# A change to a kernel

A Trainium2 kernel in raw Bass. Each change is traced through the code before it is run; then its result is given, and at the end why.

## The inputs

From the reference program:

~~~python
D_MODEL = 2048
BATCH = 1
SEQ = 256
DEPTH = 1
HEAD_DIM = 128
MIX_WIDTH = D_MODEL
N_HEADS_DIFF = MIX_WIDTH // (2 * HEAD_DIM)
N_HEADS_DIL = MIX_WIDTH // (2 * HEAD_DIM)
DIFF_QK_DIM = HEAD_DIM // 2
DIFF_WIDTH = N_HEADS_DIFF * HEAD_DIM
DIL_WIDTH = N_HEADS_DIL * HEAD_DIM
IN_COLS = 3 * DIFF_WIDTH + 3 * DIL_WIDTH
D_FF = 4 * D_MODEL
DILATION_CONFIGS = ((128, 1), (512, 4), (2048, 16))
BLOCK = 128
ROPE_THETA = 10000.0
LN_EPS = 1e-5
SUBLN_EPS = 1e-5
NEG = -1e30
DEEPNORM_ALPHA = (2.0 * DEPTH) ** 0.25
DEEPNORM_BETA = (8.0 * DEPTH) ** -0.25
kernel_name = "hymba_diffattn_dilated_sqrelu_deepnorm"
_drawn_inputs = setup_inputs
def setup_inputs(seed: int = 0) -> dict:
    key = jax.random.key(seed)
    ks = jax.random.split(key, 16)
    f32 = jnp.float32
    x = jax.random.normal(ks[0], (BATCH, SEQ, D_MODEL), f32)
    w_in = jax.random.normal(ks[1], (DEPTH, D_MODEL, IN_COLS), f32) * D_MODEL ** -0.5
    col_scale = jnp.concatenate([
        jnp.ones((2 * DIFF_WIDTH,), f32), jnp.full((DIFF_WIDTH,), DEEPNORM_BETA, f32),
        jnp.ones((2 * DIL_WIDTH,), f32), jnp.full((DIL_WIDTH,), DEEPNORM_BETA, f32)])
    w_in = w_in * col_scale
    lambda_q1 = 0.1 * jax.random.normal(ks[2], (DEPTH, DIFF_QK_DIM), f32)
    lambda_k1 = 0.1 * jax.random.normal(ks[3], (DEPTH, DIFF_QK_DIM), f32)
    lambda_q2 = 0.1 * jax.random.normal(ks[4], (DEPTH, DIFF_QK_DIM), f32)
    lambda_k2 = 0.1 * jax.random.normal(ks[5], (DEPTH, DIFF_QK_DIM), f32)
    subln_g = 1.0 + 0.02 * jax.random.normal(ks[6], (DEPTH, HEAD_DIM), f32)
    w_out = jax.random.normal(ks[7], (DEPTH, MIX_WIDTH, D_MODEL), f32) * (MIX_WIDTH ** -0.5 * DEEPNORM_BETA)
    ln1_g = 1.0 + 0.02 * jax.random.normal(ks[8], (DEPTH, D_MODEL), f32)
    ln1_b = 0.02 * jax.random.normal(ks[9], (DEPTH, D_MODEL), f32)
    w_ff1 = jax.random.normal(ks[10], (DEPTH, D_MODEL, D_FF), f32) * (D_MODEL ** -0.5 * DEEPNORM_BETA)
    w_ff2 = jax.random.normal(ks[11], (DEPTH, D_FF, D_MODEL), f32) * (D_FF ** -0.5 * DEEPNORM_BETA)
    ln2_g = 1.0 + 0.02 * jax.random.normal(ks[12], (DEPTH, D_MODEL), f32)
    ln2_b = 0.02 * jax.random.normal(ks[13], (DEPTH, D_MODEL), f32)
    return {"x": x, "w_in": w_in, "lambda_q1": lambda_q1, "lambda_k1": lambda_k1,
            "lambda_q2": lambda_q2, "lambda_k2": lambda_k2, "subln_g": subln_g,
            "w_out": w_out, "ln1_g": ln1_g, "ln1_b": ln1_b, "w_ff1": w_ff1,
            "w_ff2": w_ff2, "ln2_g": ln2_g, "ln2_b": ln2_b}
def setup_inputs(seed=0):
    import zlib
    import numpy as np
    out = dict(_drawn_inputs(seed))
    spreads = {}
    factors = {'lambda_k2': 6.302,
     'subln_g': 22.287,
     'ln1_g': 7.801,
     'ln1_b': 7.542,
     'ln2_g': 8.483,
     'ln2_b': 8.076}
    for name, (base, spread) in spreads.items():
        noise = np.random.default_rng([zlib.crc32(name.encode()), seed]).standard_normal(out[name].shape)
        drawn = base * np.exp(spread * noise) if base else spread * noise
        out[name] = __import__('jax').numpy.asarray(drawn.astype(out[name].dtype))
    for name, factor in factors.items():
        out[name] = (out[name] * factor).astype(out[name].dtype)
    return out
~~~

## The kernel

This version passes the check below. Parts that the changes do not touch are left out, as marked.

~~~python
import concourse.bass as bass
import numpy as np
from concourse import mybir
P = 128
F32 = mybir.dt.float32
F32R = mybir.dt.float32r
ALU = mybir.AluOpType
ACT = mybir.ActivationFunctionType
AX = mybir.AxisListType
SEQ, D_MODEL, D_FF, HEAD_DIM = 256, 2048, 8192, 128
TT = SEQ // P
HEADS = D_MODEL // HEAD_DIM
N_DIFF = HEADS // 2
HALF_DIM = HEAD_DIM // 2
KT = D_MODEL // P
KT_FF = D_FF // P
NC = 512
CHUNKS = D_MODEL // NC
CHUNKS_FF = D_FF // NC
KU = 2
SLOTS = 4
UPH = KT // KU
GROUPS = 4
PER_GROUP = HEADS // GROUPS
IN_CHUNKS = 3 * GROUPS
U_OUT = UPH * IN_CHUNKS
U_FF1 = U_OUT + UPH * CHUNKS
TPC = NC // P
WARM_UP = 10
SPARE = 2
BY_TOK = SLOTS + SPARE
PIECES = [(tt, c) for tt in range(TT) for c in range(CHUNKS)]
OUT_ORDER = ([(n, k) for n in range(2) for k in range(UPH - 2)]
             + [(n, k) for k in (UPH - 2, UPH - 1) for n in range(2)]
# ... lines 35 to 44 stand in the diff
for group in range(GROUPS):
    pairs = [(which, group, half) for half in range(2) for which in range(2)]
    IN_PLAN += [(2, group, 0)] + pairs if group == 0 else pairs + [(2, group, 0)]
IN_UNITS = [(c, k) for c, (which, group, half) in enumerate(IN_PLAN)
            for k in range(UPH if which == 2 else KT // KQ)]
CHUNK_END = [max(u for u, (c, k) in enumerate(IN_UNITS) if c == i) for i in range(len(IN_PLAN))]
ROPE_CHUNK = [i for i, (which, group, half) in enumerate(IN_PLAN) if which < 2]
VALUE_CHUNK = [i for i, (which, group, half) in enumerate(IN_PLAN) if which == 2]
ROPE_AFTER = [CHUNK_END[i] for i in ROPE_CHUNK]
VALUES_AFTER = [CHUNK_END[i] for i in VALUE_CHUNK]
FF_PARTS = ((0, 7), (7, 16))
FAST_CHUNKS = range(1, CHUNKS_FF - 1)
MIXED = CHUNKS_FF - 2
BLOCKS = [12 if c == MIXED else 11 if c in FAST_CHUNKS else 8 for c in range(CHUNKS_FF)]
HID_AT = [2 * sum(BLOCKS[FF_PARTS[c >= FF_PARTS[0][1]][0]:c]) for c in range(CHUNKS_FF)]
HALF = D_MODEL // 2
FF1_PART = UPH * FF_PARTS[0][1]
def pass_order(part, half):
    tiles = [t for c in range(*FF_PARTS[part]) for t in (TPC * c, TPC * c + 2)]
    fast = [t for t in tiles if t % TPC == 2 and t // TPC in FAST_CHUNKS]
    opens_plain = (part, half) == (1, 0)
    if opens_plain:
        fast.remove(TPC * MIXED + 2)
    plain = [t for t in tiles if t not in fast]
    order = plain[:2] if opens_plain else []
    for t, u in zip(fast, plain[len(order):]):
        order += [(t, True), u]
    order += [t for t in plain if t not in order]
    return [t if isinstance(t, tuple) else (t, False) for t in order]
PASSES = [(part, half) for part in range(2) for half in range(2)]
PAIRS = [(p, t) for p, (part, half) in enumerate(PASSES) for t, fast in pass_order(part, half)]
FAST = [fast for part, half in PASSES for t, fast in pass_order(part, half)]
PASS_START = [min(q for q, (of, t) in enumerate(PAIRS) if of == p) for p in range(len(PASSES))]
PASS_END = [max(q for q, (of, t) in enumerate(PAIRS) if of == p) + 1 for p in range(len(PASSES))]
NTH = [FAST[:q].count(FAST[q]) for q in range(len(PAIRS))]
FAST_END = [FAST[:end].count(True) for end in PASS_END]
# ... lines 81 to 90 left out
LAMBDA_INIT = 0.8 - 0.6
# ... lines 92 to 106 left out
    for at, dim in ((T_ROPE_A, HALF_DIM), (T_ROPE_B, HEAD_DIM)):
# ... lines 108 to 118 left out
    for at, added in ((T_MASK_A, np.where(causal, 0.0, NEG)),
                      (T_MASK_B, np.where(count > 0, np.log(np.maximum(count, 1)), NEG))):
# ... lines 121 to 124 left out
    return slice(0, P) if tt == 0 else slice(P, KEYS)
def hybrid_layer(nc, x, x_turned, w_in, lq1, lk1, lq2, lk2, subln_g, w_out, ln1_g, ln1_b, w_ff1, w_ff2,
                 ln2_g, ln2_b, table, out):
    base = -(-nc.sbuf_base // 64) * 64
    KB = 1024
    def at(name, shape, dtype, offset):
        return nc.alloc_sbuf_tensor_at(name, shape, dtype, offset=base + offset)
    w_raw = at("w_raw", [P, SLOTS, KU * NC], F32, 0)
    w_hi = at("w_hi", [P, SLOTS, KU * NC], F32R, 16 * KB)
    w_lo = at("w_lo", [P, SLOTS, KU * NC], F32R, 32 * KB)
    relu = at("relu", [P, TT, NC], F32, 48 * KB)
    hidden = at("hidden", [P, 12, P], F32, 48 * KB)
    mid = at("mid", [P, 2, NC], F32, 48 * KB)
    small = at("small", [P, 128], F32, 54 * KB)
    ident_t = at("ident_t", [P, P], F32, 54 * KB + 512)
    X0 = 55 * KB
    x1T = at("x1T", [P, KT, 2, SEQ], F32R, X0)
    x1T_hi, x1T_lo = x1T[:, :, 0, :], x1T[:, :, 1, :]
    H0 = X0 + 32 * KB
    hid = at("hid", [P, 97 * KB // 4], F32R, H0)
    zeros = at("zeros", [P, P], F32, H0)
    ln2_gb = at("ln2_gb", [P, 2, D_MODEL], F32, H0)
    mixT_hi = at("mixT_hi", [P, HEADS, SEQ], F32R, H0)
    mixT_lo = at("mixT_lo", [P, HEADS, SEQ], F32R, H0 + 16 * KB)
    xT = at("xT", [P, KT, 2, SEQ], F32R, H0 + 32 * KB)
    xT_hi, xT_lo = xT[:, :, 0, :], xT[:, :, 1, :]
    ln1_gb = at("ln1_gb", [P, 2, D_MODEL], F32, H0 + 64 * KB)
    side_hi = at("side_hi", [P, SLOTS, KU * NC], F32R, H0 + 32 * KB)
    side_lo = at("side_lo", [P, SLOTS, KU * NC], F32R, H0 + 48 * KB)
    side_raw = at("side_raw", [P, SLOTS, KU * NC], F32, H0 + 80 * KB)
    A0 = H0 + 80 * KB
    tables = at("tables", [P, T_COLS - P], F32, A0)
    qk_sum = at("qk_sum", [P, 2, SEQ], F32, A0 + 8 * KB)
    qk_rot = at("qk_rot", [P, 2, SEQ], F32, A0 + 10 * KB)
    qk_cos = at("qk_cos", [P, 2, SEQ], F32, A0 + 12 * KB)
# ... lines 160 to 166 stand in the diff
    E0 = H0 + 121 * KB
    sum_raw = at("sum_raw", [P, 4 * NC], F32, E0)
    sum_lo = at("sum_lo", [P, 4 * NC], F32R, E0)
    sum_hi = at("sum_hi", [P, 4 * NC], F32R, H0 + 97 * KB)
    last_hi = at("last_hi", [P, 4 * NC], F32R, X0 + 20 * KB)
    last_lo = at("last_lo", [P, 4 * NC], F32R, H0 + 16 * KB)
    last_raw = at("last_raw", [P, 4 * NC], F32, H0 + 24 * KB)
    own_hi = [at("own_hi0", [P, 3 * NC], F32R, H0 + 74 * KB), at("own_hi1", [P, 3 * NC], F32R, X0)]
    own_lo = [at("own_lo0", [P, 3 * NC], F32R, H0 + 80 * KB),
              at("own_lo1", [P, 3 * NC], F32R, X0 + 6 * KB)]
    more_raw = [at("more_raw0", [P, 4 * NC], F32, H0 + 89 * KB),
                at("more_raw1", [P, 4 * NC], F32, X0 + 12 * KB)]
    final_probs = at("final_probs", [P, KEYS], F32, 48 * KB)
    probsT = at("probsT", [P, KEYS], F32, 48 * KB + 1536)
    o_sb = at("o_sb", [P, TT, P], F32, 48 * KB + 3072)
    squares = at("squares", [P, TT, P], F32, A0 + 22 * KB)
# ... lines 183 to 189 stand in the diff
    subln_scaled, neg_lam, lam_sum, lam_exp = part(25, 1), part(26, 1), part(28, 2), part(30, 2)
    mean_var, inv_std, var_eps = part(32, 4), part(36, 2), part(38, 2)
    eps_sum = part(42, 2)
    stats = part(48, TT * CHUNKS * 6)
    lam_in = at("lam_in", [P, 4, HALF_DIM], F32, A0 + 23 * KB)
    lam_prod = at("lam_prod", [P, 2, HALF_DIM], F32, H0 + 64 * KB)
    spare_out_hi = at("spare_out_hi", [P, SPARE, KU * NC], F32R, X0 + 16 * KB)
    spare_lo = at("spare_lo", [P, SPARE, KU * NC], F32R, X0 + 24 * KB)
    def bank(name, first, count):
        return nc.alloc_psum_tensor(name, [P, count, NC], F32)
    low_ps, high_ps = bank("low_ps", 0, 2 * TT), bank("high_ps", 4, 2 * TT)
    proj_ps = [low_ps[:, 0:TT, :], low_ps[:, TT:2 * TT, :]]
    acc_ps = proj_ps[0]
    scores_ps = high_ps[:, 0:2, :]
    turn_ps, out_ps = high_ps[:, 2:3, :], high_ps[:, 3:4, :]
    piece_ps = [scores_ps[:, 0, :], scores_ps[:, 1, :], turn_ps[:, 0, :], out_ps[:, 0, :]]
    sems = {}
    def sem(name):
        sems[name] = nc.alloc_semaphore(name)
        return sems[name]
    w_loaded = [sem(f"w_loaded{s}") for s in range(SLOTS)]
    side_loaded = [sem(f"side_loaded{s}") for s in range(SLOTS)]
    side_rounded, side_split = sem("side_rounded"), sem("side_split")
    half_loaded = [sem(f"half_loaded{k}") for k in range(SLOTS)]
    half_rounded, half_split = sem("half_rounded"), sem("half_split")
    w_rounded, w_split, w_used = sem("w_rounded"), sem("w_split"), sem("w_used")
    ident_loaded, tables_loaded = sem("ident_loaded"), sem("tables_loaded")
    x_loaded = [sem(f"x_loaded{k}") for k in range(UPH)]
    lam_loaded, gb1_loaded, gb2_loaded = sem("lam_loaded"), sem("gb1_loaded"), sem("gb2_loaded")
    lam_mult, lam_summed, lam_exped, lam_ready = (
        sem("lam_mult"), sem("lam_summed"), sem("lam_exped"), sem("lam_ready"))
    powers_ready, zeroed = sem("powers_ready"), sem("zeroed")
    y1_loaded, x_rounded, x_split = sem("y1_loaded"), sem("x_rounded"), sem("x_split")
    turned, turn_rounded, turn_split = sem("turned"), sem("turn_rounded"), sem("turn_split")
    proj_done, v_copied = sem("proj_done"), sem("v_copied")
# ... lines 225 to 230 left out
    pv_done, squared = sem("pv_done"), sem("squared")
    mean_ready, root_ready, scale_ready = sem("mean_ready"), sem("root_ready"), sem("scale_ready")
    o_ready, o_turned = sem("o_ready"), sem("o_turned")
    mix_rounded, mix_split = sem("mix_rounded"), sem("mix_split")
# ... lines 235 to 278 left out
    def maps_of(h):
        return 2 if h < N_DIFF else 1
    def in_chunk(i):
        g, part = i // 3, i % 3
        return 6 * (g // 2) + 2 * part + g % 2
# ... lines 284 to 298 left out
    def sync_program(sp):
# ... lines 300 to 308 left out
        for u in range(UPH, U_OUT):
            load_in_unit(sp, u)
            if u in X_AT:
                cols = slice(X_AT.index(u) * KU * P, (X_AT.index(u) + 1) * KU * P)
# ... lines 313 to 347 left out
        for i, (tt, cols) in enumerate(LAST_PIECES):
# ... lines 349 to 360 left out
    def load_pair(sp, q):
        p, t = PAIRS[q]
        part, half = PASSES[p]
        if q == 0:
            sp.wait_ge(w_used, U_FF1 + UPH)
        elif q == LAST:
            sp.wait_ge(fast_used, 3 * (FAST_END[2] + LAST_AFTER))
            sp.wait_ge(plain_used, PLAIN_END[2] + LAST_AFTER)
        elif q in (1, 2, PART_END, PART_END + 1):
            sp.wait_ge(w_split, U_FF1 + UPH * FF_PARTS[part][1] - (2 if q in (1, PART_END) else 0))
        elif q == PART_END + 2:
            sp.wait_ge(plain_split, 2 * PLAIN_END[1])
        elif q == PART_END + 5:
            sp.wait_ge(w_used, U_FF1 + UPH * CHUNKS_FF)
        elif FAST[q - 3]:
# ... lines 376 to 381 left out
    def tensor_program(pe):
        def warm_up(count):
            for _ in range(count):
                pe.matmul(proj_ps[1][:, 0, 0:P], zeros[:, :], zeros[:, :], start=True, stop=True)
# ... lines 386 to 409 left out
        def products(u, k, left_hi, left_lo, acc, cols, kts, free=None, tok_done=None, tts=(0, 1),
# ... lines 411 to 415 left out
            for tt in tts:
                if free is not None and k == 0:
                    free(tt)
                slot = u % SLOTS if isinstance(u, int) else k % SLOTS
                ins = half_products(k, home or (w_hi, w_lo, slot), left_hi, left_lo, acc, cols,
                                    kts, tt)
                if tt == TT - 1:
                    ins.then_inc(w_used, 1)
                elif tok_done is not None and KU * (k + 1) == kts:
                    ins.then_inc(tok_done, 1)
        def tok_by_tok(unit, first, count, inside=None):
            for tt in range(TT):
                for k in range(first, first + count):
                    unit(k, tts=(tt,))
                    if inside and (tt, k) in inside:
                        inside[tt, k]()
        def score(h):
            if h == 0:
                pe.wait_ge(ident_loaded, 16)
            g, j = h // PER_GROUP, h % PER_GROUP
            pe.wait_ge(roped, 4 * g + 2 * (j // 2) + 2)
            width = P // maps_of(h)
            for m in range(maps_of(h)):
                rows = slice(m * width, (m + 1) * width)
                for tt in range(TT):
                    ins = pe.matmul(scores_ps[:, m, keys_of(tt)],
                                    qT[rows, g % 2, j, tt * P:(tt + 1) * P],
                                    kT[rows, g % 2, j, 0:(tt + 1) * P], start=True, stop=True)
            ins.then_inc(scores_done, 1)
        def turn_probs(h):
            pe.wait_ge(combined, h + 1)
            if h:
                pe.wait_ge(probsT_copied, h)
            for b in range(3):
                ins = pe.transpose(turn_ps[:, 0, b * P:(b + 1) * P],
                                   final_probs[:, b * P:(b + 1) * P], ident_t[:, :])
            ins.then_inc(probs_turned, 1)
        def weigh_values(h):
# ... lines 454 to 471 stand in the diff
            ins.then_inc(o_turned, 1)
        def between_units(u):
            if u in OUTPUT_AT:
                turn_output(OUTPUT_AT.index(u))
            if u in VALUES_AT:
                weigh_values(VALUES_AT.index(u))
            if u in PROBS_AT:
                turn_probs(PROBS_AT.index(u))
            if u in SCORE_AT:
                score(SCORE_AT.index(u))
        def qk_products(u, k, banks):
            pe.wait_ge(w_split, u + 1)
            slot = u % SLOTS
            for b in range(2):
                for kk in range(KQ):
                    t = KQ * k + kk
                    cols = slice(kk * 2 * P + b * P, kk * 2 * P + (b + 1) * P)
                    def of_hi():
                        return pe.matmul(banks[:, b, :], w_hi[:, slot, cols],
                                         xT[:, t, :, :].rearrange("p h t -> p (h t)"),
                                         start=(t == 0), stop=(t == KT - 1))
                    def of_lo():
                        return pe.matmul(banks[:, b, 0:SEQ], w_lo[:, slot, cols], xT[:, t, 0, :],
                                         start=False, stop=False)
                    if t == 0:
                        of_hi()
                        of_lo()
                    else:
                        of_lo()
                        ins = of_hi()
            ins.then_inc(w_used, 1)
        def first_unit(k):
            for kk in range(KU):
                t, cols = KU * k + kk, slice(kk * NC, (kk + 1) * NC)
                pe.wait_ge(x_rounded, k + 1)
                pe.wait_ge((half_rounded, w_rounded)[kk], k + 1)
                for tt in range(TT):
                    pe.matmul(proj_ps[0][:, tt, :], xT_hi[:, t, tt * P:(tt + 1) * P],
                              w_hi[:, k, cols], start=(t == 0), stop=False)
                pe.wait_ge(x_split, k + 1)
                for tt in range(TT):
                    pe.matmul(proj_ps[0][:, tt, :], xT_lo[:, t, tt * P:(tt + 1) * P],
                              w_hi[:, k, cols], start=False, stop=False)
                pe.wait_ge((half_split, w_split)[kk], k + 1)
                for tt in range(TT):
                    ins = pe.matmul(proj_ps[0][:, tt, :], xT_hi[:, t, tt * P:(tt + 1) * P],
                                    w_lo[:, k, cols], start=False, stop=False)
            ins.then_inc(w_used, 1)
        def in_unit(u):
            c, k = IN_UNITS[u]
            if k == 0 and c >= 2:
                if c - 2 in VALUE_CHUNK:
                    pe.wait_ge(v_copied, VALUE_CHUNK.index(c - 2) + 1)
                else:
                    pe.wait_ge(qk_summed, ROPE_CHUNK.index(c - 2) + 1)
# ... lines 527 to 531 left out
            if IN_PLAN[c][0] == 2:
                products(u, k, lambda t: xT_hi[:, t, :], lambda t: xT_lo[:, t, :], proj_ps[c % 2], NC,
                         KT)
            else:
                qk_products(u, k, proj_ps[c % 2])
# ... lines 537 to 541 left out
        def out_unit(i, tts=(0, 1)):
            n, k = OUT_ORDER[i]
            def free(tt):
                if n == 0:
                    pe.wait_ge(qk_summed, 4 * GROUPS)
                elif n == 1:
                    pe.wait_ge(v_copied, GROUPS)
                else:
                    pe.wait_ge(y1_summed, TT * (n - 2) + tt + 1)
            if n < 2:
                pe.wait_ge(mix_split, KU * (k + 1))
            spare = i >= UPH * CHUNKS - SPARE
            products(U_OUT + i, k, lambda t: mixT_hi[:, t, :], lambda t: mixT_lo[:, t, :],
                     proj_ps[n % 2], NC, KT, free, out_done, tts,
# ... lines 556 to 559 left out
        after = {(1, UPH - 4): 0, (1, UPH - 2): 1}
        tok_by_tok(lambda k, tts: out_unit(UPH * (CHUNKS - 1) + k, tts), UPH - BY_TOK, BY_TOK,
                   {when: lambda i=i: transpose_piece(i) for when, i in after.items()})
        def first_ff1_unit(k, tts=(0, 1)):
            def free(tt):
                pe.wait_ge(y1_summed, TT * (CHUNKS - 2) + tt + 1)
            for tt in tts:
                pe.wait_ge(turn_split, PIECES.index((tt, KU * k // TPC)) + 1)
# ... lines 568 to 577 left out
        def hidden_unit(i, k, banks):
            if k == 0 and i > 1:
                if i == 2:
                    pe.wait_ge(hid_split, 1)
                elif i == FF_PARTS[1][0]:
                    pe.wait_ge(low_drained, 2)
                elif i == FF_PARTS[1][0] + 1:
# ... lines 585 to 624 left out
        def fast_group(q):
            p, t = PAIRS[q]
            part, half = PASSES[p]
# ... lines 628 to 633 left out
            def of_own(n):
                cols = slice(n * NC, (n + 1) * NC)
                return own_hi[part][:, cols], own_lo[part][:, cols]
# ... lines 637 to 682 left out
        after = {(0, 0): 2, (0, 2): 3, (0, 5): 4, (1, 0): 5, (1, 1): 6, (1, 3): 7}
# ... lines 684 to 696 left out
            pair_group(q)
        def tail_products(q, tt, half):
            pe.wait_ge(plain_split, 2 * (NTH[q] + 1))
            for n in range(2):
                ins = plain_products(q, n, tt, half, False, q == len(PAIRS) - 1 and n == 1)
            return ins
        blocks = [(tt, half) for tt in range(TT) for half in range(2)]
        tail = range(len(PAIRS) - TAIL, len(PAIRS))
        for tt, half in blocks[:2]:
            for q in tail[:-1]:
                tail_products(q, tt, half)
        for tt, half in blocks[:2]:
            tail_products(tail[-1], tt, half).then_inc(tail_done, 1)
        for tt, half in blocks[2:]:
            for q in tail:
                ins = tail_products(q, tt, half)
            ins.then_inc(tail_done, 1)
    def scalar_program(act):
        def round_unit(u, slot, lap, back=SLOTS, units=1):
            act.wait_ge(w_loaded[slot], 16 * lap)
            if u >= SLOTS:
                act.wait_ge(w_used, u - (back - 1))
            act.activation(w_hi[:, slot, :], w_raw[:, slot, :], ACT.Copy).then_inc(w_rounded, units)
        def round_spare(n, slot, lap, hi):
            act.wait_ge(w_loaded[slot], 16 * lap)
            act.activation(hi[:, n, :], w_raw[:, slot, :], ACT.Copy).then_inc(w_rounded, 1)
        def step(n):
            round_unit(n + SLOTS, n % SLOTS, n // SLOTS + 2)
        def ahead_mlp(first, k, back=SLOTS, units=1):
            round_unit(first + (k + SLOTS), k % SLOTS, first // SLOTS + (k // SLOTS + 1),
                       back=back, units=units)
        def round_x(i):
            act.wait_ge(x_loaded[i], 16)
            act.activation(xT_hi[:, i * KU:(i + 1) * KU, :], x_raw[:, i * KU:(i + 1) * KU, :],
                           ACT.Copy).then_inc(x_rounded, 1)
# ... lines 732 to 738 stand in the diff
            if r:
                act.wait_ge(roped, r)
            act.activation(qk_sum[:, :, :], proj_ps[i % 2][:, :, SEQ:2 * SEQ], ACT.Copy).then_inc(
                low_copied, 1)
        def rotate(r):
            act.wait_ge(qk_summed, r + 1)
            half = P // maps_of(PER_GROUP * (r // 4)) // 2
            for first in range(0, P, 2 * half):
                for a, b in ((first, first + half), (first + half, first)):
                    ins = act.activation(qk_rot[a:a + half, :, :], qk_sum[b:b + half, :, :], ACT.Copy)
            ins.then_inc(rotated, 1)
        def exponentials(h):
            act.wait_ge(max_found, 2 * h + 2)
            for tt in range(TT):
                for m in range(maps_of(h)):
                    i = 2 * tt + m
                    ins = act.activation(probs[:, m, keys_of(tt)], scores[:, m, keys_of(tt)], ACT.Exp,
                                         bias=neg_max[:, i:i + 1], accum_out=row_sum[:, i:i + 1])
            ins.then_inc(exp_done, 1)
        def copy_probsT(h):
            act.wait_ge(probs_turned, h + 1)
            act.activation(probsT[:, :], turn_ps[:, 0, 0:KEYS], ACT.Copy).then_inc(probsT_copied, 1)
        def square_sums(h):
            act.wait_ge(pv_done, h + 1)
# ... lines 763 to 769 stand in the diff
            act.wait_ge(scale_ready, h + 1)
            for tt in range(TT):
                ins = act.activation(o_sb[:, tt, :], out_ps[:, 0, tt * P:(tt + 1) * P], ACT.Copy,
                                     scale=o_scale[:, tt:tt + 1])
            ins.then_inc(o_ready, 1)
        def round_mix(h):
            if h < N_DIFF:
                act.wait_ge(o_turned, h + 1)
            else:
                act.wait_ge(pv_done, h + 1)
            act.activation(mixT_hi[:, h, :], out_ps[:, 0, SEQ:2 * SEQ], ACT.Copy,
                           scale=subln_scaled if h < N_DIFF else 1.0).then_inc(mix_rounded, 1)
        def attention_before(n):
            if n - 1 in SCORE_AT:
                exponentials(SCORE_AT.index(n - 1))
        def attention_after(n):
            if n in ROPE_AFTER:
                copy_low(ROPE_AFTER.index(n))
            if n - 1 in ROPE_AFTER:
# ... lines 789 to 796 stand in the diff
                h = VALUES_AT.index(n)
                if h < N_DIFF:
# ... lines 799 to 804 stand in the diff
            round_x(k)
            for kk, (loaded, rounded) in enumerate(((half_loaded[k], half_rounded),
                                                    (w_loaded[k], w_rounded))):
                cols = slice(kk * NC, (kk + 1) * NC)
                act.wait_ge(loaded, 16)
                act.activation(w_hi[:, k, cols], w_raw[:, k, cols], ACT.Copy).then_inc(rounded, 1)
        for k in range(SLOTS):
            round_x(SLOTS + k)
            step(k)
        for n in range(SLOTS, U_OUT + UPH * (CHUNKS - 1)):
            if n == UPH + 2:
                act.wait_ge(lam_loaded, 16 * 5)
                act.activation(subln_scaled, subln, ACT.Copy,
                               scale=(1.0 - LAMBDA_INIT) * HEAD_DIM ** 0.5)
                act.wait_ge(lam_summed, 2)
                act.activation(lam_exp, lam_sum, ACT.Exp).then_inc(lam_exped, 1)
            attention_before(n)
            step(n)
            attention_after(n)
        def round_piece(i):
            tt, c = PIECES[i]
            act.wait_ge(turned, i + 1)
            act.activation(x1T_hi[:, c * TPC:(c + 1) * TPC, tt * P:(tt + 1) * P],
                           piece_ps[i % 4].rearrange("p (k t) -> p k t", k=TPC),
                           ACT.Copy).then_inc(turn_rounded, 1)
        last_out = U_OUT + UPH * (CHUNKS - 1)
        def round_side(k):
            act.wait_ge(side_loaded[k], 16)
            act.activation(side_hi[:, k, :], side_raw[:, k, :], ACT.Copy).then_inc(side_rounded, 1)
        step(last_out)
        round_side(0)
        step(last_out + 1)
        for n in range(SPARE):
            round_spare(n, n + SLOTS - SPARE, U_FF1 // SLOTS, spare_out_hi)
        for k in range(1, SLOTS):
            round_side(k)
# ... lines 841 to 851 left out
        def round_first_hidden():
            act.wait_ge(hid_turned, 1)
            act.activation(hid_part(0, False), scores_ps.rearrange("p b n -> p (b n)"),
                           ACT.Copy).then_inc(hid_rounded, 1)
        def copy_low_part(i):
            act.wait_ge(w_used, UPH * i + (U_FF1 + UPH))
            act.wait_ge(hid_split, i)
            act.activation(hidden[:, 0:2 * TPC, :].rearrange("p (k h) t -> p k (h t)", h=TT),
                           banks_of(i)[:, :, SEQ:2 * SEQ], ACT.Copy).then_inc(hid_copied, 1)
        def round_hidden(i):
            act.wait_ge(hid_squared, i + 1)
            act.activation(hid_part(i, False), hidden[:, 0:BLOCKS[i], :].rearrange("p b t -> p (b t)"),
                           ACT.Copy).then_inc(hid_rounded, 1)
        def round_late(n):
# ... lines 866 to 871 left out
            act.activation(w_hi[:, n % SLOTS, :], w_raw[:, slot, :], ACT.Copy).then_inc(w_rounded, 1)
        def round_plain(q):
            n = NTH[q]
            part = PASSES[PAIRS[q][0]][0]
# ... lines 876 to 878 left out
            elif n in (0, 1, PLAIN_END[1], PLAIN_END[1] + 1):
                act.wait_ge(w_used, U_FF1 + UPH * FF_PARTS[part][1] - (2 if n in (0, PLAIN_END[1]) else 0))
            else:
                act.wait_ge(plain_used, n - 1)
            for b in range(2):
                cols = slice(b * HALF, (b + 1) * HALF)
                act.activation(plain_home(n)[0][:, cols], pair_raw(q)[:, cols], ACT.Copy).then_inc(
                    plain_rounded, 1)
        def round_sums(q):
            g = NTH[q]
            act.wait_ge(fast_summed, 3 * g + 1)
            act.activation(sum_hi[:, 0:2 * NC], sum_raw[:, 0:2 * NC], ACT.Copy).then_inc(fast_rounded, 1)
            act.wait_ge(fast_summed, 3 * g + 3)
            act.activation(sum_hi[:, 2 * NC:4 * NC], sum_raw[:, 2 * NC:4 * NC], ACT.Copy).then_inc(
                fast_rounded, 1)
        def round_own(q):
            g, part = NTH[q], PASSES[PAIRS[q][0]][0]
            act.wait_ge(pair_loaded[PAIR_SLOT[q]], 32 * PAIR_LAP[q])
            if part and g == FAST_END[1]:
                act.wait_ge(w_used, U_FF1 + UPH * CHUNKS_FF)
            elif g:
                act.wait_ge(fast_used, 3 * g)
            act.activation(own_hi[part][:, :], pair_raw(q)[:, NC:4 * NC], ACT.Copy).then_inc(
# ... lines 902 to 908 left out
        def copy_first(p):
# ... lines 910 to 912 left out
            act.activation(mid[:, 0, :], low_ps[:, 0, :], ACT.Copy).then_inc(first_copied, 1)
# ... lines 914 to 959 left out
    def vector_program(dve):
# ... lines 961 to 969 left out
            split_unit(first + (k + SLOTS), k % SLOTS, units)
        def split_x(i):
            dve.wait_ge(x_rounded, i + 1)
            hi, lo = (t[:, i * KU:(i + 1) * KU, :] for t in (xT_hi, xT_lo))
            dve.tensor_tensor(lo, x_raw[:, i * KU:(i + 1) * KU, :], hi.bitcast(F32),
                              ALU.subtract).then_inc(x_split, 1)
        def rope_table(r, n):
            t0 = (T_ROPE_A if r // 4 < GROUPS // 2 else T_ROPE_B) - P + n * SEQ
            return tables[:, t0:t0 + SEQ].unsqueeze(1).to_broadcast([P, 2, SEQ])
        def sum_qk(r):
            dve.wait_ge(low_copied, r + 1)
            dve.tensor_tensor(qk_sum[:, :, :], proj_ps[ROPE_CHUNK[r] % 2][:, :, 0:SEQ],
                              qk_sum[:, :, :], ALU.add).then_inc(qk_summed, 1)
            dve.wait_ge(qk_summed, r + 1)
            dve.tensor_tensor(qk_cos[:, :, :], qk_sum[:, :, :], rope_table(r, 0),
                              ALU.mult).then_inc(rope_terms, 1)
        def rope(r):
            dve.wait_ge(rotated, r + 1)
            dve.tensor_tensor(qk_rot[:, :, :], qk_rot[:, :, :], rope_table(r, 1),
                              ALU.mult).then_inc(rope_terms, 1)
            dve.wait_ge(rope_terms, 2 * r + 2)
            group, half = r // 4, r // 2 % 2
            dst = (qT, kT)[r % 2][:, group % 2, 2 * half:2 * half + 2, :]
            dve.tensor_tensor(dst, qk_cos[:, :, :], qk_rot[:, :, :], ALU.add).then_inc(roped, 1)
        def mask_and_max(h):
            maps = maps_of(h)
            t0 = (T_MASK_A if maps == 2 else T_MASK_B) - P
            mask = tables[:, t0:t0 + KEYS].unsqueeze(1).to_broadcast([P, maps, KEYS])
            scale = float((P // maps) ** -0.5)
            dve.wait_ge(scores_done, h + 1)
            dve.scalar_tensor_tensor(out=scores[:, 0:maps, :], in0=scores_ps[:, 0:maps, 0:KEYS],
                                     scalar=scale, in1=mask, op0=ALU.mult,
                                     op1=ALU.add).then_inc(masked, 1)
            dve.wait_ge(masked, h + 1)
            for tt in range(TT):
# ... lines 1005 to 1020 stand in the diff
                    ins = dve.tensor_scalar(final_probs[:, keys_of(tt)], probs[:, 0, keys_of(tt)],
                                            inv_sum[:, 2 * tt:2 * tt + 1], None, ALU.mult)
                ins.then_inc(combined, 1)
                return
            dve.scalar_tensor_tensor(out=diff_scale, in0=row_sum[:, 0:4:2], scalar=neg_lam,
                                     in1=inv_sum[:, 1:4:2], op0=ALU.mult,
                                     op1=ALU.mult).then_inc(diff_scaled, 1)
            dve.wait_ge(diff_scaled, h + 1)
            for tt in range(TT):
                ins = dve.scalar_tensor_tensor(
                    out=final_probs[:, keys_of(tt)], in0=probs[:, 1, keys_of(tt)],
                    scalar=diff_scale[:, tt:tt + 1], in1=probs[:, 0, keys_of(tt)],
                    op0=ALU.mult, op1=ALU.add)
            ins.then_inc(combined, 1)
        def split_mix(h):
            dve.wait_ge(mix_rounded, h + 1)
            src, hi, lo = out_ps[:, 0, SEQ:2 * SEQ], mixT_hi[:, h, :].bitcast(F32), mixT_lo[:, h, :]
            if h < N_DIFF:
                dve.scalar_tensor_tensor(out=lo, in0=src, scalar=subln_scaled, in1=hi, op0=ALU.mult,
                                         op1=ALU.subtract).then_inc(mix_split, 1)
            else:
                dve.tensor_tensor(lo, src, hi, ALU.subtract).then_inc(mix_split, 1)
        def attention_before(n):
            if n in SCORE_AT:
                mask_and_max(SCORE_AT.index(n))
            if n - 1 in SCORE_AT:
                invert_sums(SCORE_AT.index(n - 1))
                combine(SCORE_AT.index(n - 1))
        def attention_after(n):
            if n in ROPE_AFTER:
                sum_qk(ROPE_AFTER.index(n))
            if n - 1 in ROPE_AFTER:
                rope(ROPE_AFTER.index(n - 1))
            if n in OUTPUT_AT:
                split_mix(OUTPUT_AT.index(n))
            if n in VALUES_AT and VALUES_AT.index(n) >= N_DIFF:
                split_mix(VALUES_AT.index(n))
# ... lines 1058 to 1071 left out
        def lam_sums():
            dve.wait_ge(lam_loaded, 16 * 5)
            for n in range(2):
                dve.tensor_tensor(lam_prod[:, n, :], lam_in[:, 2 * n, :], lam_in[:, 2 * n + 1, :],
                                  ALU.mult).then_inc(lam_mult, 1)
# ... lines 1077 to 1097 left out
        def add_residual(n, y, acc, tok_done, end, summed, tts=(0, 1)):
            if y is y1:
                dve.wait_ge(y1_loaded, 16 * UPH)
            for tt in tts:
# ... lines 1102 to 1106 left out
                dve.scalar_tensor_tensor(out=y[:, tt, cols], in0=y[:, tt, cols], scalar=ALPHA,
                                         in1=acc[:, tt, :], op0=ALU.mult,
# ... lines 1109 to 1118 left out
        def centre(norm, tt, cols, y, gb):
            dve.wait_ge(moments, TT * norm + tt + 1)
            dve.scalar_tensor_tensor(out=y[:, tt, cols], in0=y[:, tt, cols],
                                     scalar=mean_var[:, 2 * tt:2 * tt + 1], in1=gb[:, 0, cols],
                                     op0=ALU.subtract, op1=ALU.mult).then_inc(centred, 1)
        def finish_norm(norm, count, tt, cols, y, gb, ready):
            dve.wait_ge(centred, count)
            dve.wait_ge(std_ready, TT * norm + tt + 1)
            dve.scalar_tensor_tensor(out=y[:, tt, cols], in0=y[:, tt, cols],
                                     scalar=inv_std[:, tt:tt + 1], in1=gb[:, 1, cols],
                                     op0=ALU.mult, op1=ALU.add).then_inc(ready, 1)
        for n in range(OUT_END[0] - 1, UPH * (CHUNKS - 1)):
            done = [c for c in range(CHUNKS - 1) if n == OUT_END[c] - 1]
            for c in done:
                add_residual(c, y1, proj_ps[c % 2], out_done, U_OUT + OUT_END[c], y1_summed)
# ... lines 1134 to 1137 left out
        def sums_done(tt):
            add_residual(CHUNKS - 1, y1, proj_ps[(CHUNKS - 1) % 2], out_done, U_FF1, y1_summed, (tt,))
# ... lines 1140 to 1187 left out
        def square_first():
            dve.wait_ge(relu_done, TT)
            dve.tensor_tensor(relu[:, :, :], relu[:, :, :], relu[:, :, :], ALU.mult).then_inc(
# ... lines 1191 to 1201 left out
        def square_hidden(i):
# ... lines 1203 to 1205 left out
            dve.scalar_tensor_tensor(out=whole, in0=whole, scalar=0.0, in1=whole, op0=ALU.max,
                                     op1=ALU.mult).then_inc(hid_powered if fast else hid_squared, 1)
            if not fast:
                return
            f = FAST_CHUNKS.index(i)
# ... lines 1211 to 1263 left out
        def split_own(q):
            g, part = NTH[q], PASSES[PAIRS[q][0]][0]
            dve.wait_ge(fast_rounded, 3 * g + 3)
            dve.tensor_tensor(own_lo[part][:, :], pair_raw(q)[:, NC:4 * NC],
                              own_hi[part][:, :].bitcast(F32), ALU.subtract).then_inc(fast_split, 1)
# ... lines 1269 to 1275 left out
        def drain_low(p):
            part, half = PASSES[p]
            front = slice(half * HALF, half * HALF + NC)
            back = slice(half * HALF + NC, (half + 1) * HALF)
            alpha = 1.0 if part else ALPHA
# ... lines 1281 to 1283 left out
            dve.scalar_tensor_tensor(out=y1[:, 0, back], in0=y1[:, 0, back], scalar=alpha,
                                     in1=low_ps[:, 0, :], op0=ALU.mult, op1=ALU.add)
# ... lines 1286 to 1289 left out
            dve.scalar_tensor_tensor(out=y1[:, 1, back], in0=y1[:, 1, back], scalar=alpha,
                                     in1=mid[:, 0, :], op0=ALU.mult, op1=ALU.subtract)
            dve.wait_ge(mid_made, 4 * p + 3)
            dve.scalar_tensor_tensor(out=y1[:, :, front], in0=y1[:, :, front], scalar=alpha,
                                     in1=mid[:, 1, :].unsqueeze(1).to_broadcast([P, TT, NC]),
                                     op0=ALU.mult, op1=ALU.add).then_inc(mid_made, 1)
# ... lines 1296 to 1351 left out
        for q in range(6, PART_END):
            if q == PASS_END[0] - 1:
                end_pass(0)
            elif q == PASS_END[1] - 1:
                drain_low(1)
                split_pair(q)
            elif q != PASS_START[1]:
# ... lines 1359 to 1383 left out
        for q in range(PART_END + 6, len(PAIRS)):
            if q == PASS_END[2] - 1:
                end_pass(2)
                dve.wait_ge(y2_summed, 3 * 3)
            elif q != PASS_START[3]:
                split_pair(q)
            if q - PASS_START[3] in (3, 5, 7, 9):
                n, tt = divmod((q - PASS_START[3] - 3) // 2, TT)
                final_stats(tt, n)
        drain_low(3)
        dve.wait_ge(low_drained, 4)
        dve.wait_ge(gb2_loaded, 32)
        count = len(PIECES)
        front, back = [[cols for t, cols in LAST_PIECES if t == tt] for tt in range(TT)]
        add_tail(0, 0, 1, 1, 1)
        final_stats(0, 2)
        add_tail(0, 1, 1, 2, 2)
        final_stats(0, 3)
        final_moments(0, 6)
        for cols in front:
            centre(1, 0, cols, y1, ln2_gb)
        add_tail(1, 0, 1, 3, 3)
        final_stats(1, 2)
        finish_norm(1, count + 1, 0, front[0], y1, ln2_gb, y2_ready)
        finish_norm(1, count + 2, 0, front[1], y1, ln2_gb, y2_ready)
        add_tail(1, 1, 1, 4, 4)
        final_stats(1, 3)
        final_moments(1, 8)
        finish_norm(1, count + 3, 0, front[2], y1, ln2_gb, y2_ready)
        centre(1, 1, back[0], y1, ln2_gb)
        for n, cols in enumerate(back):
            if n + 1 < len(back):
                centre(1, 1, back[n + 1], y1, ln2_gb)
            finish_norm(1, count + 4 + n, 1, cols, y1, ln2_gb, y2_ready)
    def gpsimd_program(pool):
        pool.wait_ge(powers_ready, 2)
        def rms_scale(h):
            pool.wait_ge(squared, h + 1)
            pool.tensor_tensor(mean_sq, sum_sq, eps_sum, ALU.add).then_inc(mean_ready, 1)
# ... lines 1423 to 1429 stand in the diff
                pool.wait_ge(moments, n)
                pool.tensor_scalar(var_eps[:, tt:tt + 1], mean_var[:, 2 * tt + 1:2 * tt + 2], EPS,
                                   None, ALU.add).then_inc(var_ready, 1)
                pool.wait_ge(var_ready, n)
                pool.tensor_tensor(inv_std[:, tt:tt + 1], var_eps[:, tt:tt + 1],
                                   minus_half[:, tt:tt + 1], ALU.pow).then_inc(std_ready, 1)
        pool.wait_ge(w_used, SLOTS + 1)
        pool.dma_start(ident_t[:, :], table[:, 0:P]).then_inc(ident_loaded, 16)
        for n, v in enumerate((lq1, lk1, lq2, lk2)):
            pool.dma_start(lam_in[:, n, :], v.partition_broadcast(P).rearrange(
                "p l d -> p (l d)")).then_inc(lam_loaded, 16)
        pool.dma_start(subln, subln_g.rearrange("l d -> d l")).then_inc(lam_loaded, 16)
        pool.dma_start(tables[:, :], table[:, P:T_COLS]).then_inc(tables_loaded, 16)
        for h in range(N_DIFF):
            rms_scale(h)
        for n, v in enumerate((ln1_g, ln1_b)):
            pool.wait_ge(lam_summed, 2)
            pool.dma_start(ln1_gb[:, n, :], v.partition_broadcast(P).rearrange(
                "p l d -> p (l d)")).then_inc(gb1_loaded, 16)
        norm_scale(0)
        norm_scale(1)
    with nc.Block() as block:
        @block.sync
        def _(sp):
            sync_program(sp)
        @block.tensor
        def _(pe):
            tensor_program(pe)
        @block.scalar
        def _(act):
            scalar_program(act)
        @block.vector
        def _(dve):
            vector_program(dve)
        @block.gpsimd
# ... lines 1465 to 1484 left out
~~~

## The check

Each version is built for the chip and then run in the instruction-level simulator with its race detector on. The run must end, and the outputs must be finite and agree with the reference within bounds. A version can fail by a data race, a semaphore race, a deadlock, NaN or inf, wrong values, a read of memory that it has not written, or a refusal by the build. The simulator fills memory that was never written with NaN and refuses most reads of bytes that still belong to an earlier tile. The race detector takes semaphore waits and drains, with what follows from them, as order. Queue order serves between TensorE's matmuls and transposes, except in the row-tile case below; on another engine it does not order a compute instruction's write after an earlier compute instruction's read, whatever the distance. It also counts as data races, when nothing orders them, two engines on one PSUM bank and 32-partition quadrant, reads included; two matmuls from different row tiles of one tiling mode into one bank and quadrant; and two Pool instructions in which different Q7 cores both read or both write the same 16 partitions, the cores being counted from each operand's start partition. A wait on an engine's compute instruction covers its earlier compute instructions. Most reads of SBUF or PSUM bytes last written under another tensor's name are refused, padding included.

## Change 1, to the kernel above

~~~diff
--- before.py
+++ after.py
@@ -35,10 +35,9 @@
              + [(n, k) for n in range(2, CHUNKS) for k in range(UPH)])
 OUT_END = [OUT_ORDER.index((n, UPH - 1)) + 1 for n in range(CHUNKS)]
 SCORE_AT = [24 * (h // 4) + 22 + (6 if h < HEADS - 4 else 3) * (h % 4) for h in range(HEADS)]
-STEP = [3 if h < HEADS - 4 else 2 for h in range(HEADS)]
-PROBS_AT = [SCORE_AT[h] + STEP[h] for h in range(HEADS)]
-VALUES_AT = [SCORE_AT[h] + 2 * STEP[h] for h in range(HEADS)]
-OUTPUT_AT = [SCORE_AT[h] + 3 * STEP[h] for h in range(N_DIFF)]
+PROBS_AT = SCORE_AT[1:] + [SCORE_AT[-1] + 2]
+VALUES_AT = SCORE_AT[2:] + [SCORE_AT[-1] + 2, SCORE_AT[-1] + 4]
+OUTPUT_AT = SCORE_AT[3:N_DIFF + 2] + [VALUES_AT[N_DIFF - 1] + 3]
 KQ = 4
 X_AT = [4 * UPH + 2 * k for k in range(UPH)]
 IN_PLAN = []
@@ -160,7 +159,7 @@
     scores = at("scores", [P, 2, KEYS], F32, A0 + 19 * KB)
     qT = at("qT", [P, 2, PER_GROUP, SEQ], F32, X0)
     kT = at("kT", [P, 2, PER_GROUP, SEQ], F32, X0 + 8 * KB)
-    v_sb = at("v_sb", [P, TT, NC], F32, X0 + 16 * KB)
+    v_sb = [at(f"v_sb{n}", [P, TT, NC], F32, X0 + 16 * KB + n * 8 * KB) for n in range(2)]
     probs = at("probs", [P, 2, KEYS], F32, X0 + 20 * KB)
     x_raw = at("x_raw", [P, KT, SEQ], F32, A0 + 25 * KB)
     y1 = at("y1", [P, TT, D_MODEL], F32, A0 + 25 * KB)
@@ -183,7 +182,7 @@
     def part(first, n):
         return small[:, first:first + n]
     neg_max, row_sum = part(0, 4), part(4, 4)
-    inv_sums = [part(8, 4), part(100, 4)]
+    inv_sums = [part(8, 4), part(100, 4), part(104, 4)]
     diff_scale, sum_sq, o_scale = part(12, 2), part(14, 2), part(16, 2)
     mean_sq, root = part(18, 2), part(20, 2)
     minus_half, subln = part(22, 2), part(24, 1)
@@ -454,18 +453,22 @@
             j, maps = h % PER_GROUP, maps_of(h)
             pe.wait_ge(probsT_copied, h + 1)
             pe.wait_ge(v_copied, h // PER_GROUP + 1)
-            if h:
+            if maps == 2 and h:
+                pe.wait_ge(o_ready, h)
+            elif h:
                 pe.wait_ge(mix_split, h)
             for tt, key_tile, block in ((0, 0, 0), (1, 0, 1), (1, 1, 2)):
                 first = (0 if maps == 2 else SEQ) + tt * P
                 weights = probsT[:, block * P:(block + 1) * P]
-                values = v_sb[:, key_tile, j * P:(j + 1) * P]
+                values = v_sb[h // PER_GROUP % 2][:, key_tile, j * P:(j + 1) * P]
                 left, right = (weights, values) if maps == 2 else (values, weights)
                 ins = pe.matmul(out_ps[:, 0, first:first + P], left, right,
                                 start=(key_tile == 0), stop=(key_tile == tt))
             ins.then_inc(pv_done, 1)
         def turn_output(h):
             pe.wait_ge(o_ready, h + 1)
+            if h:
+                pe.wait_ge(mix_split, h)
             for tt in range(TT):
                 ins = pe.transpose(out_ps[:, 0, SEQ + tt * P:SEQ + (tt + 1) * P], o_sb[:, tt, :],
                                    ident_t[:, :])
@@ -732,7 +735,7 @@
         def copy_v(g):
             i = VALUE_CHUNK[g]
             act.wait_ge(w_used, CHUNK_END[i] + 1)
-            act.activation(v_sb[:, :, :], proj_ps[i % 2][:, :, :], ACT.Copy).then_inc(v_copied, 1)
+            act.activation(v_sb[g % 2][:, :, :], proj_ps[i % 2][:, :, :], ACT.Copy).then_inc(v_copied, 1)
         def copy_low(r):
             i = ROPE_CHUNK[r]
             act.wait_ge(w_used, CHUNK_END[i] + 1)
@@ -763,7 +766,7 @@
             act.wait_ge(sum_inverted, h + 1)
             for tt in range(TT):
                 ins = act.activation(squares[:, tt, :], out_ps[:, 0, tt * P:(tt + 1) * P], ACT.Square,
-                                     scale=inv_sums[h % 2][:, 2 * tt:2 * tt + 1],
+                                     scale=inv_sums[h % 3][:, 2 * tt:2 * tt + 1],
                                      accum_out=sum_sq[:, tt:tt + 1])
             ins.then_inc(squared, 1)
         def scale_output(h):
@@ -789,8 +792,6 @@
                 rotate(ROPE_AFTER.index(n - 1))
             if n in VALUES_AFTER:
                 copy_v(VALUES_AFTER.index(n))
-            if n in PROBS_AT:
-                copy_probsT(PROBS_AT.index(n))
             if n in OUTPUT_AT:
                 round_mix(OUTPUT_AT.index(n))
             if n in VALUES_AT:
@@ -799,6 +800,8 @@
                     square_sums(h)
                 else:
                     round_mix(h)
+            if n in PROBS_AT:
+                copy_probsT(PROBS_AT.index(n))
             if n - 1 in VALUES_AT and VALUES_AT.index(n - 1) < N_DIFF:
                 scale_output(VALUES_AT.index(n - 1))
         for k in range(SLOTS):
@@ -1005,16 +1008,16 @@
                 dve.tensor_reduce(neg_max[:, 2 * tt:2 * tt + maps], scores[:, 0:maps, keys_of(tt)],
                                   AX.X, ALU.max, negate=True).then_inc(max_found, 1)
         def invert_sums(h):
-            inv_sum = inv_sums[h % 2]
+            inv_sum = inv_sums[h % 3]
             dve.wait_ge(exp_done, h + 1)
-            if h >= 2:
-                dve.wait_ge(scale_ready, min(h - 1, N_DIFF))
+            if h >= 3:
+                dve.wait_ge(scale_ready, min(h - 2, N_DIFF))
             if maps_of(h) == 2:
                 dve.reciprocal(inv_sum[:, :], row_sum[:, :]).then_inc(sum_inverted, 1)
             else:
                 dve.reciprocal(inv_sum[:, 0:4:2], row_sum[:, 0:4:2]).then_inc(sum_inverted, 1)
         def combine(h):
-            inv_sum = inv_sums[h % 2]
+            inv_sum = inv_sums[h % 3]
             dve.wait_ge(sum_inverted, h + 1)
             if maps_of(h) == 1:
                 for tt in range(TT):
@@ -1423,7 +1426,7 @@
             pool.wait_ge(mean_ready, h + 1)
             pool.tensor_tensor(root, mean_sq, minus_half, ALU.pow).then_inc(root_ready, 1)
             pool.wait_ge(root_ready, h + 1)
-            pool.tensor_tensor(o_scale, root, inv_sums[h % 2][:, 0:4:2], ALU.mult).then_inc(scale_ready, 1)
+            pool.tensor_tensor(o_scale, root, inv_sums[h % 3][:, 0:4:2], ALU.mult).then_inc(scale_ready, 1)
         def norm_scale(norm):
             for tt in range(TT):
                 n = TT * norm + tt + 1
~~~

### Trace

1. Hunks in order.
- `STEP` goes; `PROBS_AT`, `VALUES_AT`, `OUTPUT_AT` become shifted copies of `SCORE_AT`.
- `v_sb` becomes two tensors, at `X0 + 16 KB` and `X0 + 24 KB`, each `[P, TT, NC]` fp32.
- `inv_sums` gains `part(104, 4)` of `small`.
- `weigh_values` waits on `o_ready >= h` for two-map heads, `mix_split >= h` for the others, and reads `v_sb[h // 4 % 2]`; `turn_output` gains `mix_split >= h`. PSUM bank `out_ps`.
- `copy_v` writes `v_sb[g % 2]`.
- `square_sums` uses `inv_sums[h % 3]`.
- ScalarE `attention_after`: `copy_probsT` moves behind `round_mix` and `square_sums`.
- `invert_sums`, `combine`: `h % 3`, wait `scale_ready >= min(h - 2, 8)` from h = 3.
- `rms_scale`: `inv_sums[h % 3]`.

2. The schedule in numbers. `SCORE_AT` = 22, 28, 34, 40, 46, 52, 58, 64, 70, 76, 82, 88, 94, 97, 100, 103.
`PROBS_AT` = 28, 34, ..., 94, 97, 100, 103, 105 (16 entries).
`VALUES_AT` = 34, 40, 46, 52, 58, 64, 70, 76, 82, 88, 94, 97, 100, 103, 105, 107 (16).
`OUTPUT_AT` = `SCORE_AT[3:10]` + [76 + 3] = 40, 46, 52, 58, 64, 70, 76, 79 (8).
Before: head h had scores at S, probs S+3, values S+6, output S+9, so values and outputs never shared a unit. Now unit 40 holds `turn_output(0)`, `weigh_values(1)`, `turn_probs(2)`, `score(3)`, in that order in `between_units`. The same pairing holds at 46, ..., 76 (output h, values h+1, h = 0..6).
Units: value chunks have `UPH` = 8 units, q/k chunks `KT // KQ` = 4. Group 0: values 0..7, pairs 8..23. Group 1: pairs 24..39, values 40..47. `VALUES_AFTER` = 7, 47, 71, 95; total 96 = `U_OUT`, which agrees with 8 × 12.

3. Space of `v_sb`. Each tensor is 2 × 512 × 4 = 4096 bytes per partition. `v_sb0` is X0+16..20 KB, as before. `probs` is 2 × 384 × 4 = 3072 bytes (KEYS = 3 × 128 from `turn_probs`), X0+20..23 KB. `v_sb1` is X0+24..28 KB, clear of `probs`, below `H0 = X0 + 32 KB`. It overlaps `spare_lo` (2 × 1024 × 4 = 8 KB, X0+24..32 KB), `x1T`, `last_hi`. The last read of `v_sb1` is `weigh_values(15)` at unit 107; `spare_lo` serves the out units `i >= 30`, units 126 and 127. Its writer on VectorE is left out, but VectorE's `split_mix(15)` waits `mix_rounded >= 16`, behind `pv_done >= 16`, at n = 107. First read of `v_sb1`: head 4 at unit 58, after `pe.wait_ge(v_copied, 2)`, which `copy_v(1)` at n = 47 raises. Overwrite: `copy_v(2)` into `v_sb0` waits `w_used >= 72`, after head 3's read at unit 52; `copy_v(3)` waits `w_used >= 96`, after head 7's read at 76. Closed by the `w_used` wait.

4. `part(104, 4)`. `stats = part(48, 48)` ends at 96, `part(100, 4)` ends at 104, `small` has 128 columns. No overlap. Slot 2 is first written by `invert_sums(2)` at n = 35; readers wait on `sum_inverted >= 3` or follow `squared`. Reuse: `invert_sums(3)` rewrites slot 0 after `scale_ready >= 1`, which is `rms_scale(0)`'s last instruction, behind `squared >= 1`. Is it reachable? `rms_scale(0)` follows `square_sums(0)` at n = 34; `invert_sums(3)` runs at n = 41. For h = 9: `scale_ready >= 7`, head 6, the slot's last user. For h = 10: 8, from `rms_scale(7)` after n = 76; needed at n = 83. The counts match.

5. Bank `out_ps = high_ps[:, 3:4, :]` is one bank of 512 fp32 columns, all 128 partitions. Its users:
- TensorE `weigh_values`, two-map heads: writes columns 0:256.
- ScalarE `square_sums`, `scale_output`: read 0:256.
- TensorE `turn_output`: writes 256:512.
- ScalarE `round_mix`, VectorE `split_mix`: read 256:512.
The Trainium skill, "PSUM — Partial Sum Buffer", states that two engines on one bank and quadrant collide even at disjoint columns, and the check counts this as a race.

6. Unit 40 on TensorE. `turn_output(0)`: waits `o_ready >= 1`, no `mix_split` wait as h = 0, two transposes, `o_turned` = 1. Then `weigh_values(1)`: waits `probsT_copied >= 2`, `v_copied >= 1`, `o_ready >= 1`. Its three matmuls write `out_ps[:, 0, 0:256]`.
ScalarE at n = 40: `round_mix(0)` waits `o_turned >= 1` and reads `out_ps[:, 0, SEQ:2 * SEQ]`. VectorE: `split_mix(0)` waits `mix_rounded >= 1` and reads the same columns.
Does any wait of `weigh_values(1)` follow those reads? `o_ready` = 1 comes from `scale_output(0)` at n = 35. `probsT_copied` = 2 comes from `copy_probsT(1)` at n = 34. `v_copied` = 1 comes from n = 7. All precede `round_mix(0)` in ScalarE's program. None involves VectorE at n = 40.
In the other direction: do the reads follow the matmuls? `round_mix(0)` waits only for the transposes. Before it, `step(40)` is `round_unit(44, ...)` with `w_used >= 41`, raised by unit 40's products. The placement of `between_units(u)` against `in_unit(u)` is left out. If it follows unit 40, `w_used` = 41 precedes `weigh_values(1)` and nothing orders the pair. If it precedes unit 40, `w_used >= 41` covers `weigh_values(1)` and this pair is closed. The passing code gives the test: `attention_before(n)` on VectorE runs `mask_and_max` at n, and ScalarE runs `exponentials` one step later, which fits either placement. ScalarE's `copy_low` sits at `n in ROPE_AFTER` waiting `w_used >= n + 1`, so step n pairs with unit n. `score(0)` at 22 waits `roped >= 2`: `rope(1)` runs at n = 16, also reachable either way. `score(12)` at 94 needs `roped >= 14`, chunks ending at 75 and 79. The printed lines do not fix the placement.

7. The removed wait. The old `pe.wait_ge(mix_split, h)` in `weigh_values(h)` was the line that kept matmuls on this bank behind `round_mix(h-1)` and `split_mix(h-1)`. For h = 1..7 it is gone; `o_ready >= h` covers only the reads of columns 0:256. Seven units (40..76) rest on the placement in step 6.

8. Remaining pairs on the bank. `turn_output(1)` at 46 waits `mix_split >= 1` and `o_ready >= 2`; `scale_output(1)` at n = 41 follows `square_sums(1)`. Closed. At n = 40 ScalarE's `square_sums(1)` reads the bank right after `round_mix(0)`, waiting `pv_done >= 2` and `sum_inverted >= 2`. VectorE's `split_mix(0)` reads the same bank after `mix_rounded >= 1`. Is one behind the other? `square_sums(1)` has no wait on `mix_split`; `pv_done` = 2 no longer implies it, the wait being removed; `sum_inverted` = 2 comes from n = 29. `split_mix(0)` waits on nothing ScalarE raises after `round_mix(0)`. Both are released by the end of `round_mix(0)`: a ScalarE read and a VectorE read of one bank and all four quadrants, unordered whatever the placement of step 6.

9. Deadlock before that? `turn_probs(1)` at 34 waits `probsT_copied >= 1` (n = 28) and `combined >= 2` (n = 29). `combine(1)` at n = 29 rewrites `final_probs` after `turn_probs(0)` at unit 28; `score(1)` follows it on TensorE, and `scores_done >= 2` covers it. `copy_probsT(1)` follows `square_sums(0)`, behind `pv_done >= 1`. No cycle up to unit 40.

10. Weighing. Steps 3, 4 and 9 close. The bank conflict of step 8, `square_sums(1)` against `split_mix(0)` on `out_ps` at n = 40, holds on every schedule; the matmul conflict of step 6 is possible at the same unit. The forecast is a data race.

Verdict before the run: it fails with a data race (chance of passing: 3 in 100).

### Result

The version failed with a data race.

~~~text
PsumBankConflict: PSUM bank conflict (core 0): Activation READ(high_ps) and the earlier PE WRITE(high_ps) both use PSUM bank 7, partitions 0-31, and nothing orders them: the earlier instruction is PE instruction #656 and engine Activation is only synchronized with PE instructions through #653.
Prior Instruction I-1604 :  PE Matmult out=[dt.float32@high_ps_set+1664:[[2048, 128], [1, 128]]] in=[dt.float32@v_sb0_75_set+640:[[1024, 128], [1, 128]], dt.float32@probsT_93_set+256:[[384, 128], [1, 128]]] start_tensor_calc=False stop_tensor_calc=True tile_size=(128, 128) tile_position=(0, 0)  update:S[pv_done]++1
Current Instruction I-7288 : ACT Activation wait:S[o_turned]>=1 out=[dt.float32r@mixT_hi_61_set:[[4096, 128], [1, 256]]] in=[dt.float32@high_ps_set+1792:[[2048, 128], [1, 256]], 0, dt.float32@small_55_set+25:[[128, 128], [1, 1]], 0] func=ActivationFunctionType.Copy  update:S[mix_rounded]++1
~~~

## Trying a fix

Step 6 found this pair: PE #656 is the last matmul of weigh_values(1), the ACT reader is round_mix(0), in bank 7. Coverage only through #653 fits between_units following unit 40's products. The repair tried here restores step 7's wait without delaying the score that VectorE awaits before split_mix.

~~~diff
--- before.py
+++ after.py
@@ -454,7 +454,5 @@
             pe.wait_ge(probsT_copied, h + 1)
             pe.wait_ge(v_copied, h // PER_GROUP + 1)
-            if maps == 2 and h:
-                pe.wait_ge(o_ready, h)
-            elif h:
+            if h:
                 pe.wait_ge(mix_split, h)
             for tt, key_tile, block in ((0, 0, 0), (1, 0, 1), (1, 1, 2)):
@@ -475,12 +473,12 @@
             ins.then_inc(o_turned, 1)
         def between_units(u):
+            if u in PROBS_AT:
+                turn_probs(PROBS_AT.index(u))
+            if u in SCORE_AT:
+                score(SCORE_AT.index(u))
             if u in OUTPUT_AT:
                 turn_output(OUTPUT_AT.index(u))
             if u in VALUES_AT:
                 weigh_values(VALUES_AT.index(u))
-            if u in PROBS_AT:
-                turn_probs(PROBS_AT.index(u))
-            if u in SCORE_AT:
-                score(SCORE_AT.index(u))
         def qk_products(u, k, banks):
             pe.wait_ge(w_split, u + 1)
~~~

The mix_split wait puts each weigh_values behind both readers of the previous head; pv_done then orders square_sums(1) behind split_mix(0), closing step 8. The wait alone would deadlock at 40: mask_and_max(3), before split_mix(0), needs score(3). Moving turn_probs and score first breaks that cycle and keeps combined before score. copy_probsT(2) still follows pv_done >= 2, protecting probsT. Left-out VectorE ordering is the main remaining risk. Chance of passing: 88 in 100.

The patched version passed the check.

The pass confirms that the restored wait with the new order in `between_units` removes the reported conflict and ends without deadlock; the patched version was not run on a chip. It cures the fault and keeps the shifted schedule and the extra buffers, but gives up the overlap of `weigh_values(h)` with the previous head's output reads. Neither the wait nor the reorder was tested alone, so no run shows the deadlock that the try foretells for the wait alone; that argument also rests on VectorE's left-out loop. The `mix_split` wait in `turn_output` is now redundant.

## Why change 1 failed

The rule, from the message and from the Trainium skill, "PSUM — Partial Sum Buffer": two engines may not use one bank and quadrant unordered, even at disjoint columns. Before the change, `pe.wait_ge(mix_split, h)` held the matmuls of `weigh_values(h)` behind both `round_mix(h-1)` and `split_mix(h-1)`. For h = 1 to 7 the change waits there only for `o_ready >= h`, which `scale_output(h-1)` raises before ScalarE reaches `round_mix(h-1)`.

A chip could be harmed: the matmuls directly follow, in TensorE's queue, the transposes that release the read, and the skill page states that such an overlap raises `PSUM_COLLISION` and mostly gives the reader wrong data.

The trace in hindsight. The verdict rested on step 8's pair, `square_sums(1)` against `split_mix(0)`, not on the reported one. That pair follows from the code and the same removed wait, but no run shows it. Steps 6 and 7 named the reported pair and the lost `mix_split` wait, yet step 10 ranked it only "possible", because the placement of `between_units` is left out. The result settles this: `w_used >= 41` does not cover `weigh_values(1)`. The patched version orders step 8's pair as well, through `pv_done >= 2`.

Step 2 is false in part: "probs S+3, values S+6" held for heads 0 to 11; heads 12 to 15 had S+2 and S+4, and only heads 0 to 7 had an output. Step 5's list of the bank's users is incomplete: `weigh_values` of the one-map heads writes columns 256:512, and `piece_ps[3]` is the same bank. Step 3 rested on the left-out writer of `spare_lo`.

To carry over. When a wait before a matmul is narrowed to the readers of its own columns, list every ScalarE and VectorE access to the same PSUM bank and quadrants, at any column, and find the wait that orders each against the matmul and against the accesses of the other engine.
